# A change to a kernel

A Trainium2 kernel in raw Bass. Each change is traced through the code before it is run; then its result is given, and at the end why.

## The inputs

From the reference program:

~~~python
D_MODEL = 1024
BATCH = 1
SEQ = 256
DEPTH = 2
CHUNK = 64
EPS = 1e-6
HEAD_DIM = 64
ATTN_WIDTH = D_MODEL // 2
ATTN_HEADS = ATTN_WIDTH // HEAD_DIM
ROPE_DIM = HEAD_DIM // 4
ROPE_THETA = 500000.0
IDX_HEADS = 4
IDX_DIM = 64
IDX_SCALE = (IDX_DIM ** -0.5) * (IDX_HEADS ** -0.5)
TOPK_MAX = 256
QBLOCK = 64
CONV_WIDTH = D_MODEL // 2
CONV_GROUPS = 8
CONV_K = 3
N_BRANCH = 2
MLP_HIDDEN = 4 * D_MODEL
PROJ_SIZES = (ATTN_WIDTH, ATTN_WIDTH, ATTN_WIDTH, IDX_HEADS * IDX_DIM, IDX_DIM, IDX_HEADS,
              CONV_WIDTH, CONV_WIDTH, CONV_WIDTH, N_BRANCH * D_MODEL)
IN_COLS = sum(PROJ_SIZES)
DEPTH_2 = 1
N_HEADS_A = 8
N_KV_A = 2
GROUP_A = N_HEADS_A // N_KV_A
N_HEADS_B = 8
WINDOW = 128
WIN_BLOCK = 128
T5_BUCKETS = 32
T5_MAX_DIST = 128
GRID_W = 64
NA_ROWS = 8
NA_COLS = 16
PEER_HEADS = 8
PEER_KEYS = 128
N_EXPERTS = PEER_KEYS * PEER_KEYS
PEER_QDIM = 256
PEER_HALF = PEER_QDIM // 2
PEER_TOPK = 16
PEER_CHUNK = 128
NEG = -1e30
W_QA = N_HEADS_A * HEAD_DIM
def setup_inputs(seed=0):
    out = dict(first_inputs(seed))
    for name, value in second_inputs(seed + 1).items():
        if name != "x":
            out[name + "_2"] = value
    return out
def setup_inputs(seed=0):
    import zlib
    import numpy as np
    out = dict(_drawn_inputs(seed))
    spreads = {}
    factors = {'norm1_g_2': 4.387,
     'sink_a_2': 64.0,
     'out_norm_a_2': 58.667,
     'out_norm_b_2': 51.328,
     'final_g_2': 23.235,
     'norm2_g_2': 13.419}
    for name, (base, spread) in spreads.items():
        noise = np.random.default_rng([zlib.crc32(name.encode()), seed]).standard_normal(out[name].shape)
        drawn = base * np.exp(spread * noise) if base else spread * noise
        out[name] = __import__('jax').numpy.asarray(drawn.astype(out[name].dtype))
    for name, factor in factors.items():
        out[name] = (out[name] * factor).astype(out[name].dtype)
    return out
~~~

## The kernel

This version passes the check below. Parts that the changes do not touch are left out, as marked.

~~~python
import math
import numpy as np
from contextlib import ExitStack
import concourse.bass as bass
from concourse import mybir
F32 = mybir.dt.float32
F32R = mybir.dt.float32r
U32 = mybir.dt.uint32
ALU = mybir.AluOpType
ACT = mybir.ActivationFunctionType
AX = mybir.AxisListType
ENG = mybir.EngineType
P = 128
T, D = 256, 1024
NT, KD = T // P, D // P
LAYERS = 2
H, DH = 8, 64
W = H * DH
KW = W // P
# ... lines 20 to 26 left out
EPS = 1e-6
# ... lines 28 to 30 left out
PH, PK, PT = 8, 128, 16
# ... lines 32 to 40 left out
AHEAD = 3
# ... lines 42 to 51 left out
class Line:
    def __init__(self, eng, sem):
        self.eng, self.sem, self.n, self.seen = eng, sem, 0, {}
    def wait(self, *marks):
        for mark in marks:
            if mark is None:
                continue
            sem, value = mark
            if isinstance(value, int):
                if self.seen.get(sem.name, 0) >= value:
                    continue
                self.seen[sem.name] = value
            self.eng.wait_ge(sem, value)
    def done(self, instruction):
        instruction.then_inc(self.sem, 1)
        self.n += 1
        return self.sem, self.n
    def go(self, marks, method, *args, **kw):
        self.wait(*marks)
        return self.done(method(*args, **kw))
    def restart(self):
        self.n, self.seen = 0, {}
def build(nc, stream, x_in, gains1, gains2, gain_cols, conv_w, w_ada, b_ada, c_cols, kept_in, rope_in, na_mask_in,
          t5_in, t5_hot, rpb_pad, sinks, sub_keys, gain_out, out):
    ctx = ExitStack()
    with ctx:
        def sb(c, name, shape, dt=F32):
            return c.enter_context(nc.sbuf_tensor(name, shape, dt))
        def sem(name):
            return ctx.enter_context(nc.semaphore(name))
# ... lines 82 to 89 left out
        u_hi = sb(ctx, "u_hi", [P, KD, T], F32R)
# ... lines 91 to 94 left out
        ident, iota, iota16 = kept[:, 0:P], kept[:, P:2 * P], kept[:, 2 * P:2 * P + PT]
        st = sb(ctx, "st", [P, 10, NT])
# ... lines 97 to 100 left out
        bank = [ctx.enter_context(nc.psum_tensor(f"bank{i}", [P, 512], F32)) for i in range(8)]
# ... lines 102 to 107 left out
        s_kept, s_gain0, s_gain, s_cw, s_rope, s_c = (sem(n) for n in (
# ... lines 109 to 134 left out
        PE = Line(nc.tensor, sem("s_pe"))
        AC = Line(nc.scalar, sem("s_ac"))
        VE = Line(nc.vector, sem("s_ve"))
        lines = (PE, AC, VE)
        compute = bass.OrderedEngineSet([ENG.PE, ENG.Activation, ENG.DVE])
        V, S, M, G = nc.vector, nc.scalar, nc.tensor, nc.gpsimd
        at = {"piece": 0, "quads": 0}
        bank_marks = [[None, None], [None, None]]
        def dyn(k):
            return at["quads"] * k
        def split_hi(c):
            s = c % RING
            nc.scalar.wait_ge(landed[s], dyn(16) + 16 * (c // RING + 1))
            if c >= RING:
                nc.scalar.wait_ge(s_used, dyn(RING) + (c - RING + 1))
            nc.scalar.activation(w_hi[:, s, :], raw[:, s, :], ACT.Copy).then_inc(s_hi, 1)
# ... lines 151 to 172 left out
        def piece_b(o, rhs_hi, rhs_lo, kt=KD, parts=1, last=False, ready=None):
            s = next_piece(last)
            for part in range(parts):
                for k in range(kt):
                    if ready is not None:
                        PE.wait(*ready[k])
# ... lines 179 to 182 left out
        def two_pieces(outs, ready):
            slots = [next_piece(), next_piece()]
            n = dyn(RING) + at["piece"]
            for k in range(KD):
                PE.wait(*ready[k])
                w = slice(k * P, (k + 1) * P)
                for o, s in zip(outs, slots):
                    i = mm3(o, w_hi[:, s, w], w_lo[:, s, w], u_hi[:, k, :], u_lo[:, k, :], k == 0, k == KD - 1)
# ... lines 191 to 193 left out
        def piece_a(o, lhs, ks, width, first, final):
            s = next_piece()
            for j, k in enumerate(ks):
                for tt in range(NT):
                    lh, ll = (u[:, k, tt * P:(tt + 1) * P] for u in lhs)
                    for n in range(width // 512):
                        col = j * width + n * 512
                        last = final and j == len(ks) - 1
                        i = mm3(o[tt][n], lh, ll, w_hi[:, s, col:col + 512],
                                w_lo[:, s, col:col + 512], first and j == 0, last)
                        if last and width == D:
                            bank_marks[tt][n] = PE.done(i) if tt + n < NT else None
            m = used(i)
            if final and width == D:
                bank_marks[NT - 1][1] = m
            return m
        def run(steps):
            for _ in steps:
                pass
        norm_late, junk_mark, got_sums = [], [None], [None]
        free = {}
        def take(i):
            PE.wait(*free.get(i, ()))
        def keep_clock(b, n):
            for _ in range(n):
                M.matmul(bank[b][:, :], one_r[:, 0:1].to_broadcast([P, P]), one_r[:, 0:1].to_broadcast([P, 512]),
                         start=True, stop=True, skip_group_check=True)
        def transposes(b, sources, marks):
            take(b)
            PE.wait(*marks)
            for j, src in enumerate(sources):
                i = M.transpose(bank[b][:, j * P:(j + 1) * P], src, ident)
            return PE.done(i)
        def split_bank(src, hi, lo, mark, extra=()):
            m = AC.go((mark, *extra), S.activation, hi, src, ACT.Copy)
            return VE.go((m, mark), V.tensor_tensor, lo, src, hi.bitcast(F32), ALU.subtract), m
        def root(ss, n, m, width=1):
            v, minus_half, y, t = (ss[:, j, 0:n] for j in (1, 2, 3, 4))
            guess = ROOT_GUESS + 0.5 * math.log2(width) * 2 ** 23
            m1 = VE.go((m,), V.tensor_scalar, y.bitcast(U32), v.bitcast(U32), -0.5, guess, ALU.mult, ALU.add)
            m = VE.go((m,), V.tensor_scalar, minus_half, v, -0.5 / width, None, ALU.mult)
            VE.wait(m1)
            marks = [m] * n
            for _ in range(3):
                for i in range(n):
                    c = slice(i, i + 1)
                    marks[i] = VE.go((marks[i],), V.scalar_tensor_tensor, t[:, c], y[:, c], minus_half[:, c], y[:, c],
                                     ALU.mult, ALU.mult)
                for i in range(n):
                    c = slice(i, i + 1)
                    marks[i] = VE.go((marks[i],), V.scalar_tensor_tensor, y[:, c], t[:, c], 1.5, y[:, c],
                                     ALU.add, ALU.mult)
            return marks[n - 1]
        def squares(src, junk, row, marks, tt):
            for n in range(2):
                cols = slice(n * 512, (n + 1) * 512)
                m = AC.go((marks[tt][n], junk_mark[0]), S.activation, junk, src[:, tt, cols], ACT.Square,
# ... lines 251 to 259 stand in the diff
            if scale is None:
                m = VE.go((bank_marks[tt][n],), V.tensor_tensor, cols, cols, bank[b][:, :], ALU.add)
            else:
                m = VE.go((bank_marks[tt][n], scale[1]), V.scalar_tensor_tensor, cols, bank[b][:, :],
                          scale[0][:, tt:tt + 1], cols, ALU.mult, ALU.add)
            free[b] = (m,)
            return m
        def gain_chunk(x, gain, tt, n, *marks):
            cols = slice(n * 512, (n + 1) * 512)
            return VE.go(marks, V.tensor_tensor, xn[:, tt, cols], x[:, tt, cols], gain[:, cols], ALU.mult)
        def turn_chunk(tt, n, m, ready):
            b = (6, 7, 0, 1)[2 * tt + n]
            i = transposes(b, [xn[:, tt, k * P:(k + 1) * P] for k in range(4 * n, 4 * n + 4)], (m, (s_kept, 16)))
            rows = slice(tt * P, (tt + 1) * P)
            m1 = AC.go((i,), S.activation, u_hi[:, 4 * n:4 * n + 4, rows],
                       bank[b][:, :].rearrange("p (k n) -> p k n", k=4), ACT.Copy)
            norm_late.append((b, n, tt, m1, i, ready))
        def lower_next():
            b, n, tt, m1, i, ready = norm_late.pop(0)
            rows = slice(tt * P, (tt + 1) * P)
            m = VE.go((m1, i), V.tensor_tensor, u_lo[:, 4 * n:4 * n + 4, rows],
                      bank[b][:, :].rearrange("p (k n) -> p k n", k=4),
                      u_hi[:, 4 * n:4 * n + 4, rows].bitcast(F32), ALU.subtract)
            free[b] = (m1, m)
            ready[tt][n] = (m1, m)
        def held_pieces(count, lhs, acc, steps, whole=False, ahead=True):
            c = at["piece"]
            next_piece(not ahead)
            at["piece"] += count - 1
            for tt in range(NT):
                for n in range(2):
                    cols = slice(n * 512, (n + 1) * 512)
                    for j in range(count):
# ... lines 293 to 295 left out
                        i = mm3(acc[tt][n], *lhs(j, tt), w_hi[:, s, cols], w_lo[:, s, cols],
                                whole and j == 0, j == count - 1)
                        if tt + n == NT:
                            i.then_inc(s_used, 1)
                    bank_marks[tt][n] = PE.done(i) if tt + n < NT else (s_used, dyn(RING) + (c + count))
                    next(steps, None)
            return list(range(c + AHEAD + 1, c + AHEAD + count))
        def added_and_gained(count, lhs, acc, x, gain, scale=None):
            ready, marks, gained = [[(), ()], [(), ()]], [[None, None], [None, None]], {}
            def tile(tt, n):
                marks[tt][n] = add_chunk(x, tt, n, scale)
                gained[tt, n] = gain_chunk(x, gain, tt, n, marks[tt][n])
            def steps():
# ... lines 309 to 314 left out
                squares(x, space_junk, 5, marks, 0)
# ... lines 316 to 322 left out
            splits = held_pieces(count, lhs, acc, steps())
# ... lines 324 to 332 left out
        def acc_banks():
            for b in range(4):
                take(b)
            return [[bank[0][:, :], bank[1][:, :]], [bank[2][:, :], bank[3][:, :]]]
        SAME_GROUP = [slice(h, h + 2) for h in range(0, H, 2)]
        SAME_PARITY = [slice(h, h + 3, 2) for h in (0, 1, 4, 5)]
        def attention(tt, nk, q, k, v, bias, bias_mark, buf, o, marks, pairs, sink=None):
            p, pt = buf["p"], buf["pt"]
            mx, nm, sm, ri, es = (buf["rows"][:, j, :] for j in range(5))
            for hp in range(H // 2):
                sbank = buf["score_banks"][hp]
                take(sbank)
                PE.wait(*marks)
                for e, h in enumerate(range(H)[pairs[hp]]):
                    i = M.matmul(bank[sbank][:, e * nk:(e + 1) * nk], q(h), k(h), start=True, stop=True,
                                 skip_group_check=True)
# ... lines 349 to 366 left out
            for h in range(H):
                m1 = AC.go((m,), S.activation, p[:, h, 0:nk], p[:, h, 0:nk], ACT.Exp,
                           bias=nm[:, h:h + 1], accum_out=sm[:, h:h + 1])
# ... lines 370 to 378 left out
            for kt in range(nk // P):
                for g in range(2):
# ... lines 381 to 384 left out
                    src = bank[b][:, :].rearrange("p (h n) -> p h n", h=4)
# ... lines 386 to 395 left out
            PE.wait(*buf["pt_marks"].values())
# ... lines 397 to 410 left out
        def weave(main, side, every=1):
# ... lines 412 to 418 left out
        xn = sb(ph1, "xn", [P, NT, D])
        space = sb(ph1, "space", [P, 4, D])
# ... lines 421 to 456 left out
        nc.sync.dma_start(kept[:, :], kept_in).then_inc(s_kept, 16)
        for tt in range(NT):
# ... lines 459 to 511 left out
        def store_ada(g):
# ... lines 513 to 515 left out
            G.dma_start(ada_dram[g:g + 1, :], b_ada[g:g + 1, :], accum_op=ALU.add).then_inc(s_biased, 16)
# ... lines 517 to 525 left out
        x_marks = [[(s_x[tt], 16)] * 2 for tt in range(NT)]
# ... lines 527 to 530 left out
        PE.wait(ones)
        keep_clock(4, 3)
        PE.wait((s_gain0, 16))
# ... lines 534 to 544 left out
        for tt in range(NT):
            turn_chunk(tt, 0, gained[tt][0], u_ready)
        split_hi(0)
        for tt in range(NT):
# ... lines 549 to 555 left out
        for tt in range(NT):
            got_sums[0] = squares(x, space_junk, 5, x_marks, tt)
        for layer in range(LAYERS):
# ... lines 559 to 562 left out
            def main_part():
# ... lines 564 to 593 left out
                for tt in range(NT):
                    mv = AC.go((m, got["rm"]), S.activation, v_sb[:, tt, :], bank[tt][:, :], ACT.Copy,
                               scale=rm[:, 0, tt:tt + 1])
# ... lines 597 to 660 left out
            def rope_of(name, dst, f, parts, b):
                n = parts * T
                d = dst[:, :] if name == "ik" else dst[:, f:f + 2, :].rearrange("p a n -> p (a n)")
                PE.wait(got[name, f], (s_rope, 32))
                VE.wait((s_rope, 32))
# ... lines 666 to 675 left out
            def side_part():
# ... lines 677 to 680 left out
                diag = score[:, 0, :].rearrange("p (t n) -> p t n", t=NT)
# ... lines 682 to 687 left out
                PE.wait(m)
# ... lines 689 to 703 left out
                PE.wait(got["iwT"])
# ... lines 705 to 717 left out
                for tt in range(NT):
                    nk = (tt + 1) * P
                    PE.wait(got["iq", 0, "r"], got["ik", 0, "r"])
                    b = (2, 3)
                    for h in range(IH):
# ... lines 723 to 726 left out
                        i = M.matmul(bank[bb][:, (h // 2) * nk:(h // 2 + 1) * nk],
                                     iqT[r0:r0 + DH, h // 2, tt * P:(tt + 1) * P],
                                     ikT[r0:r0 + DH, 0:nk], start=True, stop=True,
                                     skip_group_check=True)
# ... lines 731 to 733 left out
                    for h in range(IH):
                        src = bank[b[h % 2]][:, (h // 2) * nk:(h // 2 + 1) * nk]
# ... lines 736 to 743 left out
                    src = sc
                    for r in range(TOPK // 8):
# ... lines 746 to 748 left out
                        src = dst
# ... lines 750 to 764 left out
                VE.wait((s_t5w, 16))
# ... lines 766 to 787 left out
            PE.wait(*got["o"], *got["y"])
            merged, u_marks = [], []
            def split_merged(g):
                src = cc[:, g % 2, :].rearrange("p (a n) -> p a n", a=2)
# ... lines 792 to 818 left out
            acc = acc_banks()
            held = 3
            for k in range(KD - held):
                PE.wait(*u_marks[k // 2])
                piece_a(acc, U, (k,), D, k == 0, False)
            PE.wait(*u_marks[-1], *u_marks[-2])
            VE.wait((s_gain, 48))
# ... lines 826 to 856 left out
            def ada_piece(g, k):
# ... lines 858 to 865 left out
                else:
                    nc.vector.wait_ge(s_ada, n)
                    nc.vector.scalar_tensor_tensor(total, ada_raw[:, k % ADA_RING, :], c_act[:, k:k + 1], total,
                                                   ALU.mult, ALU.add).then_inc(s_ada, 1)
            def ada_split(g):
# ... lines 871 to 873 left out
                nc.scalar.activation(ada_hi, total, ACT.Copy).then_inc(s_ahi, 1)
                nc.vector.wait_ge(s_ahi, n + 1)
                nc.vector.tensor_tensor(ada_lo, total, ada_hi.bitcast(F32), ALU.subtract).then_inc(s_alo, 1)
            def ada_sum(g):
# ... lines 878 to 880 left out
                for half in range(2):
                    cols = slice(half * 512, (half + 1) * 512)
                    M.matmul(bank[6 + half][:, :], ones, ada_hi[:, cols], start=True, stop=False,
                             skip_group_check=True)
                    i = M.matmul(bank[6 + half][:, :], ones, ada_lo[:, cols], start=False, stop=True,
                                 skip_group_check=True)
# ... lines 887 to 900 left out
            acc = acc_banks()
# ... lines 902 to 927 left out
            for b in (6, 7):
                free[b] = ((s_row, (layer + 1) * ADA_PER_LAYER),)
            last_tiles = [(a_hi, a_lo, 1), (o_hi, o_lo, 0), (o_hi, o_lo, 1)]
            last_downs = (3, lambda j, tt: [a[:, last_tiles[j][2], tt * P:(tt + 1) * P] for a in last_tiles[j][0:2]],
                          acc)
            nc.scalar.wait_ge(s_free, (layer + 1) * ADA_PER_LAYER + 1)
            if layer < LAYERS - 1:
                u_ready = added_and_gained(*last_downs, x, gains[:, layer + 1, :], mlp_scale)
                assert at["piece"] == (layer + 1) * N_LAYER
        ph1a.close()
        ph1b = ph1.enter_context(ExitStack())
        gains_b = sb(ph1b, "gains_b", [P, 2, D])
        gate1 = sb(ph1b, "gate1", [P, D])
        gcol = sb(ph1b, "gcol", [P, 2, KD])
        acol = sb(ph1b, "acol", [P, 4, KD])
        st2, sst = sb(ph1b, "st2", [P, 6, NT]), sb(ph1b, "sst", [P, 2, 6, NT])
        mx_hi, mx_lo = sb(ph1b, "mx_hi", [P, KD, T], F32R), sb(ph1b, "mx_lo", [P, KD, T], F32R)
# ... lines 945 to 952 left out
        qbT = sb(ph1b, "qbT", [P, KW, T])
        hT = sb(ph1b, "hT", [P, 4, T])
        og, junk = sb(ph1b, "og", [P, 2, W]), sb(ph1b, "junk", [P, 2, W])
# ... lines 956 to 965 left out
        def load_column(j, g, done):
            G.dma_start(acol[:, j, :], ada_dram[g:g + 1, :].rearrange("a (k p) -> p (a k)", p=P),
                        allow_slow_non_contiguous=True).then_inc(done, 16)
# ... lines 969 to 971 left out
        for n in range(ADA_PER_LAYER * KD):
# ... lines 973 to 982 left out
            if n == 2 * KD + 3:
                G.dma_start(gains_b[:, :, :], gains2.partition_broadcast(P)).then_inc(s_gain2, 16)
            if n % KD == 3 and n > KD:
                store_ada((LAYERS - 1) * ADA_PER_LAYER + n // KD - 1)
        store_ada(ADA_GROUPS - 1)
        G.wait_ge(s_biased, 16 * ADA_GROUPS)
        G.dma_start(gate1[:, :], ada_dram[2:3, :].partition_broadcast(P).rearrange(
            "p a n -> p (a n)")).then_inc(s_ada2, 16)
        for j, g in ((2, 3), (3, 4)):
            load_column(j, g, s_ada2)
        ada_norm1, ada_rest = (s_ada1, 16 * 2), (s_ada2, 16 * 3)
        got = {}
# ... lines 995 to 1010 stand in the diff
                    if e:
                        m = AC.go((i, scaled, *old), S.activation, hT[:, k % 4, :], bank[b][:, e * T:(e + 1) * T],
                                  ACT.Identity, bias=acol[:, 2 * j, k:k + 1], scale=acol[:, 2 * j + 1, k:k + 1])
                    else:
# ... lines 1015 to 1026 stand in the diff
        scaled = column_scale(0, ada_norm1)
        x_marks, g_marks = [[None, None], [None, None]], [[None, None], [None, None]]
        def sum_of(tt, n):
            cols = slice(n * 512, (n + 1) * 512)
# ... lines 1031 to 1068 stand in the diff
                                  st2[:, 3, tt:tt + 1], gains_b[:, 0, :], ALU.mult, ALU.mult)
        def masked(n):
            c = BIAS_W // GRID_W
            bb = bias_b[:, 2 * n:2 * n + 2, :].rearrange("p h (q c) -> p (h q) c", c=GRID_W)
            got["bias_b"] = VE.go(((s_na, 16 * (1 + 2 * H)),), V.tensor_tensor, bb, bb,
                                  na_mask[:, :].unsqueeze(1).to_broadcast([P, 2 * c, GRID_W]), ALU.add)
        bufs = [{**buf, "score_banks": (0, 1), "turn_banks": (6, 0)},
                {"p": p2, "pt": xn[:, :, :].rearrange("p t (h n) -> p t h n", h=H), "rows": rows2,
                 "score_banks": (2, 3), "turn_banks": (7, 2)}]
        def unit(tt, kind, q, k, v, bias, bias_mark, o, ready, order, turn_banks, limit=None):
            own = bufs[tt]
            p, pt = own["p"], own["pt"]
            mx, nm, sm, ri, es = (own["rows"][:, j, :] for j in range(5))
            for hp, heads in enumerate(order):
                sbank = own["score_banks"][hp % 2]
                take(sbank)
                PE.wait(*(got[name] for name in ready[hp]))
                for e, h in enumerate(range(H)[heads]):
                    i = M.matmul(bank[sbank][:, e * T:(e + 1) * T], q(h), k(h), start=True, stop=True,
                                 skip_group_check=True)
                m = PE.done(i)
                m = VE.go((m, *bias_mark, own.get("p_free")), V.scalar_tensor_tensor, p[:, heads, :],
                          bank[sbank][:, :].rearrange("p (a n) -> p a n", a=2), DH ** -0.5, bias(heads),
                          ALU.mult, ALU.add)
                free[sbank] = (m,)
# ... lines 1094 to 1097 left out
            else:
# ... lines 1099 to 1101 left out
                e_m = VE.go((m,), V.tensor_tensor, es, limit, nm, ALU.add)
            yield
            for h in range(H):
                m1 = AC.go((m,), S.activation, p[:, h, :], p[:, h, :], ACT.Exp, bias=nm[:, h:h + 1],
                           accum_out=sm[:, h:h + 1])
                if h == H // 2 - 1:
                    yield
            if limit is not None:
                e_m = AC.go((e_m,), S.activation, es, es, ACT.Exp)
                m = VE.go((m1, e_m), V.tensor_tensor, sm, sm, es, ALU.add)
# ... lines 1112 to 1115 left out
            marks = []
            for kt in range(NT):
                for g in range(2):
                    b = turn_banks[g]
                    i = transposes(b, [p[:, h, kt * P:(kt + 1) * P] for h in range(4 * g, 4 * g + 4)], (m1,))
                    dst = pt[:, kt, 4 * g:4 * g + 4, :]
                    src = bank[b][:, :].rearrange("p (h n) -> p h n", h=4)
                    if g:
                        m = VE.go((i, own.get("pt_free")), V.tensor_copy, dst, src)
                    else:
                        m = AC.go((i, own.get("pt_free")), S.activation, dst, src, ACT.Copy)
                    free[b] = (m,)
                    marks.append(m)
                own["p_free"] = i
                yield
            b = turn_banks[0]
            take(b)
            PE.wait(*marks, got[("vat", "vb")[kind]])
            for h in range(H):
                for kt in range(NT):
                    i = M.matmul(bank[b][:, h * DH:(h + 1) * DH], pt[:, kt, h, :], v(kt, h),
                                 start=kt == 0, stop=kt == NT - 1, skip_group_check=True)
            i = PE.done(i)
            own["pt_free"] = i
            m = VE.go((i, r_m, own.get("o_read")), V.tensor_tensor, o.rearrange("p (h d) -> p h d", h=H),
# ... lines 1141 to 1148 stand in the diff
            own["og_free"] = i
            rows = slice(tt * P, (tt + 1) * P)
            m2, m1 = split_bank(bank[b][:, :].rearrange("p (k n) -> p k n", k=KW),
                                mx_hi[:, kind * KW:(kind + 1) * KW, rows],
# ... lines 1153 to 1160 stand in the diff
                tt, 0, lambda h: qT[(h // 4) * DH:(h // 4 + 1) * DH, h % 4, tt * P:(tt + 1) * P],
                lambda h: kaT[(h // 4) * DH:(h // 4 + 1) * DH, :],
                lambda kt, h: va[:, kt, (h // 4) * DH:(h // 4 + 1) * DH],
                lambda heads: bias_a[:, heads, P * (1 - tt):P * (1 - tt) + T], ((s_t5b, 16), (s_sink, 16)),
                o_sb[:, tt, :], [("ka", ("qa", 0)), (("qa", 0),), (("qa", 2),), (("qa", 2),)],
                [slice(h, h + 2) for h in (0, 4, 2, 6)], (6, 0) if tt == 0 else (7, 2), sink[:, :])
        def unit_b(tt):
            return unit(
                tt, 1, lambda h: qbT[(h % 2) * DH:(h % 2 + 1) * DH, h // 2, tt * P:(tt + 1) * P],
                lambda h: kT[(h % 2) * DH:(h % 2 + 1) * DH, h // 2, :],
                lambda kt, h: v_sb[:, kt, h * DH:(h + 1) * DH],
                lambda heads: bias_b[:, heads, P * (1 - tt):P * (1 - tt) + T], (got.get("bias_b"),),
                ob_sb[:, tt, :], [(("qb", 1),), (("qb", 1),), (("qb", 3),), (("qb", 3),)],
                SAME_PARITY, (6, 4) if tt == 0 else (7, 5))
        def turned_va():
            take(7)
            PE.wait(got["va"])
            for tt in range(NT):
                i = M.transpose(bank[7][:, tt * P:(tt + 1) * P], vaT[:, tt * P:(tt + 1) * P], ident)
            i = PE.done(i)
            got["vat"] = VE.go((i,), V.tensor_copy, va[:, :, :].rearrange("p a n -> p (a n)"),
                               bank[7][:, 0:NT * P])
            free[7] = (got["vat"],)
        def evicted(b, dst, n, m):
            m = AC.go((m,), S.activation, dst, bank[b][:, 0:n], ACT.Copy)
            free[b] = (m,)
            return m
        def project():
            take(4), take(5)
            m, _ = two_pieces([bank[4][:, 0:T], bank[5][:, 0:T]], h_ready)
            got["ka"] = evicted(4, kaT[:, :], T, m)
            yield
            for f in (0, 2):
                b = 5 if f == 0 else 4
                if f:
                    take(b)
# ... lines 1197 to 1201 left out
            take(5)
# ... lines 1203 to 1205 left out
            for f in range(KW):
                b = 4 + f % 2
                take(b)
# ... lines 1209 to 1211 left out
                AC.go((m,), S.activation, kT[:, f, :], bank[b][:, 0:T], ACT.Copy)
                m = AC.go((m,), S.activation, qbT[:, f, :], bank[b][:, T:2 * T], ACT.Copy)
                free[b] = (m,)
                got["qb", f] = m
                yield
            take(4), take(5)
            for g in range(KD // 2):
                m = piece_a([[bank[4][:, :]], [bank[5][:, :]]], U, (2 * g, 2 * g + 1), 512,
                            g == 0, g == KD // 2 - 1)
                if g < KD // 2 - 1:
                    yield
            for tt in range(NT):
                mv = AC.go((m,), S.activation, v_sb[:, tt, :], bank[4 + tt][:, :], ACT.Copy)
                free[4 + tt] = (mv,)
            got["vb"] = mv
            yield
        def branch_scales(kind, tiles):
# ... lines 1229 to 1248 stand in the diff
            x_marks[tt][n] = m
# ... lines 1250 to 1256 stand in the diff
                turned_va()
            if n < 4:
                masked(n)
            if n == 4:
# ... lines 1261 to 1314 stand in the diff
        sel = sb(ctx, "sel", [P, 3, T])
        GROUP = 4
        rows_a = sb(ctx, "rows_a", [P, 2, GROUP, P])
        fresh = sb(ctx, "fresh", [P, 2, T])
        rows_b = [a[:, :, :].rearrange("p a (e n) -> p (a e) n", n=P) for a in (a_hi, a_lo)]
        qhT = Z[:, 0:N_QUERY * T].rearrange("p (f t) -> p f t", t=T)
        skT = Z[:, N_QUERY * T:N_QUERY * (T + PK)].rearrange("p (f n) -> p f n", n=PK)
        at_tail = [PH * SEL_PIECES * T]
        def tail(n):
            at_tail[0] += n
            assert at_tail[0] <= PK * T
            return Z[:, at_tail[0] - n:at_tail[0]]
        scores = tail(PH * 4 * PK).rearrange("p (h n) -> p h n", h=PH)
        hs, hs2, cand, cand2, eq = tail(512), tail(512), tail(512), tail(512), tail(512)
        val = tail(64).rearrange("p (a n) -> p a n", a=4)
        idx = tail(64).rearrange("p (a n) -> p a n", a=4)
        idxf = tail(64).rearrange("p (t s n) -> p t s n", t=2, s=2)
        pick = tail(64).rearrange("p (a n) -> p a n", a=2)
        pick_hl, pick_f = tail(64), tail(64)
        best = tail(NT * P).rearrange("p (t n) -> p t n", t=NT)
        rowcol = tail(2 * NT * P).rearrange("p (s t n) -> p s t n", s=2, t=NT)
        smx = tail(2 * NT * PH).rearrange("p (a n) -> p a n", a=2)
        AC.wait((s_park, 16))
        VE.wait((s_park, 16))
        take(4), take(5)
        pair = two_pieces([bank[4][:, 0:T], bank[5][:, 0:T]], h2_ready)
        for f in range(2):
            m = AC.go((pair[f],), S.activation, qhT[:, f, :], bank[4 + f][:, 0:T], ACT.Copy)
# ... lines 1343 to 1349 stand in the diff
            m = AC.go((m,), S.activation, qhT[:, f:f + 2, :].rearrange("p a n -> p (a n)"),
                      bank[b][:, :], ACT.Copy)
            free[b] = (m,)
        PE.wait(m, (s_sk, 16))
        for h in range(PH):
            b = h % 4
            take(b)
            for tt in range(NT):
                for side in range(2):
                    i = M.matmul(bank[b][:, (2 * tt + side) * PK:(2 * tt + side + 1) * PK],
                                 qhT[:, 2 * h + side, tt * P:(tt + 1) * P], skT[:, 2 * h + side, :],
                                 start=True, stop=True, skip_group_check=True)
            t = PE.done(i)
            m = VE.go((t,), V.tensor_copy, scores[:, h, :], bank[b][:, :])
            free[b] = (m,)
        take(0), take(1), take(2), take(3), take(4), take(5)
        VE.wait(m)
# ... lines 1367 to 1374 left out
        def top16(rows_of, m):
            m0 = [m] * len(rows_of)
            for r in range(2):
                half = slice(8 * r, 8 * r + 8)
                if r:
                    for a, (src, spare, v, ix) in enumerate(rows_of):
                        m0[a] = CH.go((m0[a],), V.match_replace, spare, v[:, 0:8], src, TAKEN)
                for a, (src, spare, v, ix) in enumerate(rows_of):
                    m0[a] = CH.go((m0[a],), V.max, v[:, half], spare if r else src)
                for a, (src, spare, v, ix) in enumerate(rows_of):
                    m = CH.go((m0[a],), V.max_index, ix[:, half], v[:, half], spare if r else src)
                yield
            got["chain"] = m
        def select(h):
# ... lines 1389 to 1396 left out
            for tt in range(NT):
                m = CH.go((m,), V.tensor_tensor,
                          cand[:, tt * 256:(tt + 1) * 256].rearrange("p (i j) -> p i j", j=PT),
                          v4[:, tt, 0, :].unsqueeze(2).to_broadcast([P, PT, PT]),
                          v4[:, tt, 1, :].unsqueeze(1).to_broadcast([P, PT, PT]), ALU.add)
# ... lines 1402 to 1445 left out
        def weigh():
# ... lines 1447 to 1456 left out
            PE.wait(m)
# ... lines 1458 to 1471 left out
        AC.wait(scores_read)
        weave(ups2(), weigh())
        AC.wait(got["sel"])
        VE.wait(got["sel"])
# ... lines 1476 to 1494 left out
        def maps(g):
            q = g % 2
            M.wait_ge(s_eq, 2 * g + 2)
            M.wait_ge(s_hs, g + 1)
            if g >= 2:
                M.wait_ge(s_m, g - 1)
                M.wait_ge(s_kept_g, g - 1)
# ... lines 1502 to 1507 left out
        def keep(g, n):
            S.wait_ge(s_g, g + 1)
            S.activation(by_tile[:, n:PK, tokens(g)], map_of(g, slice(n, PK)), ACT.Copy).then_inc(s_kept_g, 1)
        def apply(g, n):
# ... lines 1512 to 1514 left out
            V.tensor_tensor(zt, zt, map_of(g, slice(0, n)), ALU.mult).then_inc(s_m, 1)
        def up_into_maps(step, tile, kept_groups, new):
            q, cut = tile % 2, T - GROUP * kept_groups
            M.wait_ge(s_z, tile + 1)
# ... lines 1519 to 1560 left out
        M.wait_ge(s_z, PK + 1)
        keep_clock(4, 7)
        def apply_last(tiles):
            V.wait_ge(s_g, groups)
            zt = by_tile[:, tiles, tokens(groups - 1)]
            V.tensor_tensor(zt, zt, map_of(groups - 1, tiles), ALU.mult).then_inc(s_m, 1)
# ... lines 1567 to 1570 left out
        def weighted(q, tile, read, hi=a_hi, lo=a_lo):
# ... lines 1572 to 1574 left out
            S.activation(hi[:, q, :], zj, ACT.Copy).then_inc(s_ah, 1)
            V.wait_ge(s_ah, tile + 1)
            V.tensor_tensor(lo[:, q, :], zj, hi[:, q, :].bitcast(F32), ALU.subtract).then_inc(s_al, 1)
        def expert_down(q, tile, first=False, last=False):
            weighted(1 - q, tile + 1, dyn(RING) + at["piece"])
            s = next_piece()
            M.wait_ge(s_al, tile + 1)
# ... lines 1582 to 1587 left out
        acc = [[bank[0][:, :], bank[1][:, :]], [bank[2][:, :], bank[3][:, :]]]
# ... lines 1589 to 1593 left out
        quads, piece = at["quads"], at["piece"]
# ... lines 1595 to 1611 left out
        M.wait_ge(s_al, PK)
        VE.wait((s_back, 48))
        marks, done = [[None, None], [None, None]], {}
        spare = Z[:, (2 * NT + 2) * D:(2 * NT + 2) * D + 512]
        def ends():
            for tt in range(NT):
                for n in range(2):
# ... lines 1619 to 1622 left out
                    done["squares"] = AC.go((m, done.get("squares")), S.activation, spare, xr[:, tt, cols], ACT.Square,
                                            accum_out=st[:, 5 + n, tt:tt + 1])
# ... lines 1625 to 1632 left out
        for tt in range(NT):
            for n in range(2):
                cols = slice(n * 512, (n + 1) * 512)
                if n:
                    m1 = AC.go((m, marks[tt][n]), S.activation, yo[:, tt, cols], yo[:, tt, cols], ACT.Copy,
                               scale=st[:, 3, tt:tt + 1])
# ... lines 1639 to 1755 left out
~~~

## The check

Each version is built for the chip and then run in the instruction-level simulator with its race detector on. The run must end, and the outputs must be finite and agree with the reference within bounds. A version can fail by a data race, a semaphore race, a deadlock, NaN or inf, wrong values, a read of memory that it has not written, or a refusal by the build. The simulator fills memory that was never written with NaN and refuses most reads of bytes that still belong to an earlier tile.

## Change 1, to the kernel above

~~~diff
--- before.py
+++ after.py
@@ -251,9 +251,10 @@
                           accum_out=st[:, row + n, tt:tt + 1])
                 junk_mark[0] = m
             return m
-        def token_roots(m):
-            m = VE.go((m,), V.scalar_tensor_tensor, st[:, 1, :], st[:, 5, :], D * EPS, st[:, 6, :], ALU.add, ALU.add)
-            return root(st, NT, m, D)
+        def token_roots(m, tiles=slice(0, NT)):
+            m = VE.go((m,), V.scalar_tensor_tensor, st[:, 1, tiles], st[:, 5, tiles], D * EPS, st[:, 6, tiles],
+                      ALU.add, ALU.add)
+            return root(st[:, :, tiles], tiles.stop - tiles.start, m, D)
         def add_chunk(x, tt, n, scale=None):
             b = 2 * tt + n
             cols = x[:, tt, n * 512:(n + 1) * 512]
@@ -995,16 +996,29 @@
         def column_scale(j, side):
             return VE.go((side, (s_gain2, 32)), V.scalar_tensor_tensor, acol[:, 2 * j + 1, :],
                          acol[:, 2 * j + 1, :], 1.0, gcol[:, j, :], ALU.add, ALU.mult)
-        def modulated_to_u(src, marks, scaled, j):
+        diag = space[:, 3, 0:NT * P].rearrange("p (t n) -> p t n", t=NT)
+        def diagonal(tt, r):
+            return VE.go((r, (s_kept, 16)), V.tensor_scalar, diag[:, tt, :], ident, st[:, 3, tt:tt + 1], None, ALU.mult)
+        def turn_scaled(src, tt, banks, *marks):
+            PE.wait(*marks)
+            done = []
+            for g, b in enumerate(banks):
+                if tt == 0:
+                    take(b)
+                for e in range(2):
+                    k = 2 * g + e
+                    i = M.matmul(bank[b][:, e * T + tt * P:e * T + (tt + 1) * P], src[:, tt, k * P:(k + 1) * P],
+                                 diag[:, tt, :], start=True, stop=True, skip_group_check=True)
+                done.append(PE.done(i))
+            return done
+        def modulated_to_u(turned, banks, scaled, j):
             ready, late, marks_b = [], [], []
             VE.wait(scaled)
             def lower_tile(k, m, m1):
                 ready.append((m1, VE.go((m, m1), V.tensor_tensor, u_lo[:, k, :], hT[:, k % 4, :],
                                         u_hi[:, k, :].bitcast(F32), ALU.subtract)))
-            for g in range(KD // 2):
-                b = (6, 7, 0, 1)[g]
-                i = transposes(b, [src[:, tt, k * P:(k + 1) * P] for k in (2 * g, 2 * g + 1) for tt in range(NT)],
-                               marks)
+            for g, b in enumerate(banks):
+                i = turned[g]
                 for e in range(2):
                     k = 2 * g + e
                     old = ready[k - 4] if k >= 4 else ()
@@ -1015,12 +1029,18 @@
                         m = VE.go((i, *old), V.tensor_scalar, hT[:, k % 4, :],
                                   bank[b][:, e * T:(e + 1) * T], acol[:, 2 * j + 1, k:k + 1],
                                   acol[:, 2 * j, k:k + 1], ALU.mult, ALU.add)
+                    if k:
+                        m1 = AC.go((m,), S.activation, u_hi[:, k, :], hT[:, k % 4, :], ACT.Copy)
+                    else:
+                        m1 = AC.go((i, scaled), S.activation, u_hi[:, 0, :], bank[b][:, 0:T], ACT.Identity,
+                                   bias=acol[:, 2 * j, 0:1], scale=acol[:, 2 * j + 1, 0:1])
+                        marks_b.append(m1)
                     marks_b.append(m)
-                    m1 = AC.go((m,), S.activation, u_hi[:, k, :], hT[:, k % 4, :], ACT.Copy)
                     late.append((k, m, m1))
                     if len(late) > 1:
                         lower_tile(*late.pop(0))
-                free[b] = tuple(marks_b[-2:])
+                free[b] = tuple(marks_b)
+                marks_b.clear()
             lower_tile(*late.pop(0))
             return ready
         space_lo = [space[:, 0, 0:512], space[:, 2, 0:512]]
@@ -1031,38 +1051,46 @@
             x_marks[tt][n] = add_chunk(x, tt, n, mlp_scale)
             g_marks[tt][n] = VE.go((x_marks[tt][n], (s_gain2, 32)), V.tensor_tensor, xn[:, tt, cols],
                                    x[:, tt, cols], gains_b[:, 0, cols], ALU.mult)
+        def both_roots(tt):
+            c = slice(tt, tt + 1)
+            VE.wait(junk_mark[0])
+            m1 = VE.go((junk_mark[0],), V.tensor_tensor, st[:, 0, c], st[:, 5, c], st[:, 6, c], ALU.add)
+            m = VE.go((junk_mark[0],), V.tensor_tensor, st[:, 9, c], st[:, 7, c], st[:, 8, c], ALU.add)
+            m1 = VE.go((m1,), V.tensor_scalar, st2[:, 1, c], st[:, 0, c], 1.0 / D, EPS, ALU.mult, ALU.add)
+            m = VE.go((m,), V.tensor_scalar, st[:, 4, c], st[:, 9, c], 1.0 / D, None, ALU.mult)
+            m = VE.go((m, m1), V.scalar_tensor_tensor, st[:, 1, c], st2[:, 1, c], EPS, st[:, 4, c],
+                      ALU.mult, ALU.add)
+            return diagonal(tt, root(st[:, :, c], 1, m)), m1
+        diags = [None, None]
         def sums():
             for tt in range(NT):
                 for n in range(2):
+                    if tt and n:
+                        split_hi(first_split)
                     sum_of(tt, n)
                     square_of(x, 5, x_marks, tt, n)
-                    if tt + n < NT:
-                        square_of(xn, 7, g_marks, tt, n)
+                    square_of(xn, 7, g_marks, tt, n)
+                    if tt and not n:
+                        diags[0], _ = both_roots(0)
                     yield
         def square_of(src, row, marks, tt, n):
             cols = slice(n * 512, (n + 1) * 512)
             junk_mark[0] = AC.go((marks[tt][n], junk_mark[0]), S.activation, space_lo[0], src[:, tt, cols], ACT.Square,
                                  accum_out=st[:, row + n, tt:tt + 1])
             return junk_mark[0]
+        first_split = at["piece"] + AHEAD + 1
         splits = held_pieces(*last_downs, sums())
+        assert splits[0] == first_split and len(splits) == 2
+        turn_banks = (6, 7, 0, 1)
+        turn_scaled(xn, 0, turn_banks, diags[0], *g_marks[0])
         take(5)
-        keep_clock(5, 28)
-        m = VE.go((g_marks[1][1],), V.scalar_tensor_tensor, space_lo[1], xn[:, 1, 512:], 1.0, xn[:, 1, 512:],
-                  ALU.mult, ALU.mult, accum_out=st[:, 8, 1:2])
-        VE.wait(m, junk_mark[0])
-        m1 = VE.go((m,), V.tensor_tensor, st[:, 0, :], st[:, 5, :], st[:, 6, :], ALU.add)
-        m = VE.go((m,), V.tensor_tensor, st[:, 9, :], st[:, 7, :], st[:, 8, :], ALU.add)
-        m1 = VE.go((m1,), V.tensor_scalar, st2[:, 1, :], st[:, 0, :], 1.0 / D, EPS, ALU.mult, ALU.add)
-        m = VE.go((m,), V.tensor_scalar, st[:, 4, :], st[:, 9, :], 1.0 / D, None, ALU.mult)
-        m = VE.go((m, m1), V.scalar_tensor_tensor, st[:, 1, :], st2[:, 1, :], EPS, st[:, 4, :],
-                  ALU.mult, ALU.add)
-        both, mean_mark = root(st, NT, m), m1
-        split_hi(splits[0]), split_hi(splits[1])
-        m = VE.go((both, *g_marks[0]), V.tensor_scalar, xn[:, 0, :], xn[:, 0, :], st[:, 3, 0:1], None, ALU.mult)
-        m1 = AC.go((both, *g_marks[1]), S.activation, xn[:, 1, :], xn[:, 1, :], ACT.Copy, scale=st[:, 3, 1:2])
+        keep_clock(5, 14)
+        split_hi(splits[1])
         split_lo(splits[0])
-        h_ready = modulated_to_u(xn, (m, m1), scaled, 0)
+        diags[1], mean_mark = both_roots(1)
+        turned = turn_scaled(xn, 1, turn_banks, diags[1], *g_marks[1])
         split_lo(splits[1])
+        h_ready = modulated_to_u(turned, turn_banks, scaled, 0)
         U = (u_hi, u_lo)
         def own_scale(tt, r):
             got["r1", tt] = VE.go((r, *g_marks[tt]), V.scalar_tensor_tensor, x[:, tt, :], x[:, tt, :],
@@ -1141,8 +1169,12 @@
                       bank[b][:, :].rearrange("p (h d) -> p h d", h=H),
                       ri.unsqueeze(2).to_broadcast([P, H, DH]), ALU.mult)
             free[b] = (m,)
+            got["squares", kind, tt] = AC.go((m,), S.activation, junk[:, tt, :], o, ACT.Square,
+                                             accum_out=sst[:, kind, 0, tt:tt + 1])
+            yield
             cols = slice(kind * W, (kind + 1) * W)
-            og_m = VE.go((m, own.get("og_free")), V.tensor_tensor, og[:, tt, :], o, gains_b[:, 1, cols], ALU.mult)
+            og_m = VE.go((m, got["r", kind, tt], own.get("og_free")), V.scalar_tensor_tensor, og[:, tt, :], o,
+                         sst[:, kind, 3, tt:tt + 1], gains_b[:, 1, cols], ALU.mult, ALU.mult)
             yield
             b = turn_banks[1]
             i = transposes(b, [og[:, tt, c * P:(c + 1) * P] for c in range(KW)], (og_m,))
@@ -1153,8 +1185,6 @@
                                 mx_lo[:, kind * KW:(kind + 1) * KW, rows], i)
             free[b] = (m1, m2)
             got["mixed", kind, tt] = (m1, m2)
-            got["squares", kind, tt] = AC.go((m,), S.activation, junk[:, tt, :], o, ACT.Square,
-                                             accum_out=sst[:, kind, 0, tt:tt + 1])
             yield
         def unit_a(tt):
             return unit(
@@ -1229,20 +1259,16 @@
             marks = [got["squares", kind, tt] for tt in range(NT)[tiles]]
             m = VE.go(marks, V.tensor_scalar, sst[:, kind, 1, tiles], sst[:, kind, 0, tiles], 1.0 / W, EPS,
                       ALU.mult, ALU.add)
-            return root(sst[:, kind, :, tiles], len(marks), m)
-        def out_pieces(kind):
-            acc = acc_banks()
-            for tt in range(NT):
-                PE.wait(*got["mixed", kind, tt])
-            for k in range(kind * KW, (kind + 1) * KW):
-                piece_a(acc, (mx_hi, mx_lo), (k,), D, k % KW == 0, k % KW == KW - 1)
-                yield
-        def add_branch(kind, r, tt, n):
+            m = root(sst[:, kind, :, tiles], len(marks), m)
+            for tt in range(NT)[tiles]:
+                got["r", kind, tt] = m
+        def out_piece(k):
+            piece_a(acc, (mx_hi, mx_lo), (k,), D, k == 0, False)
+        def add_out(tt, n):
             cols = slice(n * 512, (n + 1) * 512)
-            b = (2 * tt + n, (4, 6, 0, 1)[2 * tt + n])[kind]
-            m = VE.go((bank_marks[tt][n], r, ada_rest, got.get(("hT", n))), V.scalar_tensor_tensor,
-                      added[:, n, :], bank[b][:, :], sst[:, kind, 3, tt:tt + 1], gate1[:, cols],
-                      ALU.mult, ALU.mult)
+            b = 2 * tt + n
+            m = VE.go((bank_marks[tt][n], ada_rest, got.get(("hT", n))), V.tensor_tensor, added[:, n, :], bank[b][:, :],
+                      gate1[:, cols], ALU.mult)
             free[b] = (m,)
             m = VE.go((m, got["r1", tt]), V.tensor_tensor, x[:, tt, cols], x[:, tt, cols], added[:, n, :], ALU.add)
             got["hT", n] = m
@@ -1250,7 +1276,7 @@
         added = hT[:, :, :].rearrange("p (n a) m -> p n (a m)", n=2)
         main, a0, a1, b0, b1 = project(), unit_a(0), unit_a(1), unit_b(0), unit_b(1)
         beside = {3: (a0,), 4: (a1,), 5: (a0,), 6: (a1, a0), 7: (a0, a1), 8: (a1,), 9: (a0,),
-                  10: (a1, a0), 11: (a1, a0), 12: (a1, b0), 13: (a0, a1), 14: (a1, b0), 15: (b1, b0),
+                  10: (a1, a0), 11: (a1, a0), 12: (a1, b0), 13: (a0, a1), 14: (a0, a1, b0), 15: (b1, b0),
                   16: (b1,), 17: (b0, b1)}
         for n, _ in enumerate(main):
             if n == 5:
@@ -1261,54 +1287,63 @@
                 r1_mark = root(st2, NT, mean_mark)
             if n in (5, 6):
                 own_scale(n - 5, r1_mark)
+            if n == 13:
+                branch_scales(0, slice(0, NT))
             for u in beside.get(n, ()):
                 next(u, None)
         for u in (a0, a1):
             run(u)
-        r_a = branch_scales(0, slice(0, NT))
-        outs = out_pieces(0)
-        for side in ((b0,), (b1,), (b0,), (b1, b0)):
-            next(outs)
+        acc = acc_banks()
+        for tt in range(NT):
+            PE.wait(*got["mixed", 0, tt])
+        for k, side in enumerate(((b0,), (b1,), (b0, b1, b0))):
+            out_piece(k)
             for u in side:
-                next(u, None)
-        next(b1, None)
-        next(b0, None)
-        add_branch(0, r_a, 0, 0), add_branch(0, r_a, 0, 1)
+                next(u)
+        next(b1)
+        branch_scales(1, slice(0, 1))
+        next(b0)
+        next(b1)
+        run(b0)
+        branch_scales(1, slice(1, 2))
+        next(b1)
+        out_piece(KW - 1)
         split(at["piece"] + AHEAD)
-        next(b1, None)
-        r_b = [None, None]
         scaled = column_scale(1, ada_rest)
+        q_splits = [at["piece"] + AHEAD + 1 + j for j in range(3)]
         def branch_sums():
-            add_branch(0, r_a, 1, 0), add_branch(0, r_a, 1, 1)
-            r_b[0] = branch_scales(1, slice(0, 1))
-            yield
+            add_out(0, 0)
             run(b1)
+            square_of(x, 5, x_marks, 0, 0)
+            yield
+            add_out(0, 1)
+            square_of(x, 5, x_marks, 0, 1)
             PE.wait(*got["mixed", 1, 1])
-            take(0), take(1)
-            add_branch(1, r_b[0], 0, 0), add_branch(1, r_b[0], 0, 1)
-            squares(x, space_lo[0], 5, x_marks, 0)
-            yield
-            r_b[1] = branch_scales(1, slice(1, 2))
-            add_branch(1, r_b[1], 1, 0)
-            yield
-            add_branch(1, r_b[1], 1, 1)
+            yield
+            add_out(1, 0)
+            square_of(x, 5, x_marks, 1, 0)
+            split_hi(q_splits[0]), split_hi(q_splits[1])
+            diags[0] = diagonal(0, token_roots(junk_mark[0], slice(0, 1)))
+            yield
+            add_out(1, 1)
+            square_of(x, 5, x_marks, 1, 1)
             yield
         PE.wait(*got["mixed", 1, 0])
-        take(4), take(6)
         splits = held_pieces(KW, lambda j, tt: [u[:, KW + j, tt * P:(tt + 1) * P] for u in (mx_hi, mx_lo)],
-                             [[bank[4][:, :], bank[6][:, :]], [bank[0][:, :], bank[1][:, :]]], branch_sums(), whole=True, ahead=False)
-        split_hi(splits[0]), split_hi(splits[1])
+                             acc, branch_sums(), ahead=False)
+        assert splits == q_splits
+        turn_banks = (6, 7, 2, 3)
+        turn_scaled(x, 0, turn_banks, diags[0], *x_marks[0])
+        take(5)
+        keep_clock(5, 14)
         split_lo(splits[0])
-        take(5)
-        keep_clock(5, 24)
-        m = squares(x, space_lo[0], 5, x_marks, 1)
+        m = token_roots(junk_mark[0], slice(1, 2))
         S.dma_start(x_dram.rearrange("t p d -> p t d"), x[:, :, :]).then_inc(s_park, 16)
         split_hi(splits[2])
-        m = token_roots(m)
-        m1 = AC.go((m, *x_marks[1]), S.activation, xn[:, 1, :], x[:, 1, :], ACT.Copy, scale=st[:, 3, 1:2])
-        m = VE.go((m,), V.tensor_scalar, xn[:, 0, :], x[:, 0, :], st[:, 3, 0:1], None, ALU.mult)
+        diags[1] = diagonal(1, m)
+        turned = turn_scaled(x, 1, turn_banks, diags[1], *x_marks[1])
         split_lo(splits[1])
-        h2_ready = modulated_to_u(xn, (m, m1), scaled, 1)
+        h2_ready = modulated_to_u(turned, turn_banks, scaled, 1)
         split_lo(splits[2])
         ph1.close()
         Z = sb(ctx, "Z", [P, PK * T])
@@ -1343,7 +1378,7 @@
             free[4 + f] = (m,)
         S.dma_start(skT, sub_keys).then_inc(s_sk, 16)
         for f in range(2, N_QUERY, 2):
-            b = 4 + (f // 2) % 2
+            b = 4 + (f // 2) % 2 if f > 2 else 6
             take(b)
             piece_b([bank[b][:, 0:T]], *U)
             m = piece_b([bank[b][:, T:2 * T]], *U)
~~~

### Trace

1. Hunks in order.
 - `token_roots` takes a `tiles` slice (`st` rows 1, 5, 6, then `root`).
 - `diag` is `space[:, 3, 0:256]`. `diagonal` writes it on VE, and `turn_scaled` multiplies `src` by it into four banks.
 - `modulated_to_u` takes finished banks. Tile k=0 of `u_hi` comes straight from PSUM on AC, and `marks_b` is cleared per bank.
 - `both_roots(tt)` works per tile, `sums` takes in `split_hi(first_split)`, and the first turn uses banks 6, 7, 0, 1.
 - `unit` squares `o` earlier, yields once more, and folds `got["r", kind, tt]` into `og`.
 - `branch_scales` stores marks. `out_piece` and `add_out` accumulate both branches in banks 0-3.
 - `beside[14]` gains a0, the tail is rescheduled, the second turn uses 6, 7, 2, 3, and query f=2 uses bank 6.

2. `token_roots` and `root`. With `tiles=slice(1, 2)`, `st[:, :, tiles]` is [P,10,1] and `root` takes `ss[:, j, 0:1]`. The default gives width 2 as before. For n=1 `marks[0]` is returned, the last write of row 3 for that column. `diagonal` waits for it before using `st[:, 3, tt:tt + 1]` as its scalar.

3. Does `turn_scaled` compute the old values? The output at partition d, column t' is the sum over t of `src[t, d]` * `diag[t, t']`, that is `src[t', d]` * r. Columns e*256 + tt*128 match the reader's `e * T:(e + 1) * T`. Every matmul is a complete group with `start=True`. The Trainium skill's PSUM page says `first_mm` clears bits, not data, so tile 0's columns survive tile 1's start. Both operands are F32 in SBUF and the output is PSUM, which is legal.

4. First tail. At tt=1, n=0, `both_roots(0)` waits `junk_mark[0]`, an AC mark after all of tile 0's squares (rows 5-8). Row 4 is read into row 1 before `root` reuses it as `t`, through chained marks. `mean_mark` is tile 1's VE count, later than tile 0's, so it covers both columns of `st2`. The removed VE square of `xn[:, 1, 512:]` is now AC's `square_of(xn, 7, ...)`, writing the same `st[:, 8, 1:2]`.

5. Could `split_hi(first_split)` hang AC? Let c be the piece at entry: `first_split` = c+4, equal to `splits[0]`. The step runs after the (1,1) matmuls of all three pieces are issued, and these carry the `s_used` increments. They do not need this split, so AC's wait is met. `split_hi(splits[1])` follows, keeping the order c+4, c+5.

6. Banks of the first turn. `take(0)` and `take(1)` wait for the adds of tile 0, and 6, 7 wait on `s_row`. Only tt=0 takes. Nothing between the two calls writes these banks, since `keep_clock(5, 14)` goes to bank 5. The returned marks are those of the second call, so a reader sees both tiles finished.

7. Is `space[:, 3]` shared with a unit's buffer? The binding of `buf["pt"]` is left out. Suppose it overlaps: every `pt` write waits for `i` of a later PE transpose, and the tensor page says matmuls finish in program order, so `diag` has been read. The second `diagonal` comes after `run(b0)`, whose VE output waited for the PV matmul's `i`. The same `i` protects `xn` as the other unit's `pt`. Uses of that row by the layers are partly unseen.

8. k=0 in `modulated_to_u`. VE writes `hT[:, 0, :]` while AC reads the same bank 6 columns. Is that a conflict? The PSUM page does count simultaneous reads by two engines in one bank as a collision on silicon. In the unchanged lines, VE's e=0 and AC's e=1 already read one bank on the same `i`, in a version that passes this check, so the check evidently does not fault two readers. PE is kept out: `marks_b` holds m1, m of k=0 and m of k=1 before `free[b]` is set. `lower_tile` waits `(m, m1)`. Any last-bit difference between AC's and VE's affine goes into `u_lo`. For k=4, `ready[0]` covers the VE read of `hT[:, 0, :]`.

9. Does `got["r", ...]` exist at each read? a0 is advanced at 3, 5, 6, 7, 9, 10, 11 (seven times), then 13 and 14. a1 is advanced at 4, 6, 7, 8, 10, 11, 12 (seven), then 13 and 14. `branch_scales(0)` runs at 13 before the eighth. b0 has 12, 14, 15, 17, then k=0 and twice at k=2: seven, then `branch_scales(1, slice(0, 1))`, then the eighth. b1 has 15, 16, 17, k=1, k=2, `next(b1)`, `next(b1)`: seven, then its scale, then the eighth. All four agree on squares at the seventh. The printed yields before it are four (row maximum, half of exp, kt=0, kt=1); lines 1094-1097 and 1112-1115 are unseen and would have to hold two. The ninth reaches the end, so bare `next` is not exhausted under that count.

10. Branch algebra. `og` is now `o` * r * gain, so the projection of both halves sums directly and `add_out` needs only the gate. `out_piece(0)` starts banks 0-3, pieces 1-3 continue, and `held_pieces` with `whole=False` adds four and stops at j=3. Do units overwrite the accumulators meanwhile? a0 and a1 are run out before `acc_banks()`. b units use (6, 4) and (7, 5) after scores, and their advances before the accumulators (four and three) are unchanged. `PE.wait` on mixed 0 covers the first half; mixed 1,0 is waited before the held pieces, mixed 1,1 before tile 1.

11. `branch_sums`. c is the piece after `out_piece(3)`, and `split` makes c+3. `q_splits` = c+4, c+5, c+6, equal to the returned range. Two of them are issued at step (1,0), before the (1,1) matmuls. If AC must wait for `s_used` there, PE still proceeds: its remaining matmuls use pieces c to c+3, already split, and mixed 1,1 precedes the AC wait in AC's queue. `diagonal(0)` needs only the earlier square. No cycle follows.

12. `added` overlays `hT`. The second `modulated_to_u` writes `hT` after `i`, and that turn waited `x_marks[1]`, the VE instruction that last read `added`. `junk[:, tt, :]` is rewritten by b after VE waited a's squares in `branch_scales` and AC then waited VE.

13. Second turn and end. `take(2)` and `take(3)` wait for the adds of tile 1. `x_dram` is stored after AC waited every `x_marks` entry in `square_of`. `Z` overlays `x`, but `qhT` writes wait for `pair`, PE marks later than the turn.

14. Bank 6 for f=2: `take(6)` waits `modulated_to_u`. The later `PE.wait(m, (s_sk, 16))` uses the last AC eviction, which is after f=2's, so users of bank 6 without a `take` are still ordered.

15. Nothing traced ends in a failure. The riskiest new access is `diag` in `space` row 3, closed on the printed lines by the PE marks that each `pt` write and unit output wait for. The hidden yields and row 3's earlier users remain the uncertainty. The forecast is that the changed kernel passes.

Verdict before the run: it passes the check (chance of passing: 82 in 100).

### Result

The version failed with a data race.

~~~text
PsumBankConflict: PSUM bank conflict (core 0): Activation READ(bank6) and the earlier DVE READ(bank6) both use PSUM bank 6, partitions 0-31, and nothing orders them: the earlier instruction is DVE instruction #947 and engine Activation is only synchronized with DVE instructions through #945.
Prior Instruction I-7927 : DVE TensorScalarPtr wait:S[s_pe]>=91 out=[dt.float32@hT_set:[[1024, 128], [1, 256]]] in=[dt.float32@bank6_set:[[512, 128], [1, 256]], dt.float32@acol_set+8:[[32, 128], [1, 1]], dt.float32@acol_set:[[32, 128], [1, 1]]] op0=AluOpType.mult reverse0=False op1=AluOpType.add reverse1=False apply_transpose=False is_tensor_scalar_addr=False is_scalar_tensor_tensor=False is_tensor_tensor_scan=False negate_second_output=False  update:S[s_ve]++1
Current Instruction I-7929 : ACT Activation wait:S[s_pe]>=91 out=[dt.float32r@u_hi_set:[[2048, 128], [1, 256]]] in=[dt.float32@bank6_set:[[512, 128], [1, 256]], dt.float32@acol_set:[[32, 128], [1, 1]], dt.float32@acol_set+8:[[32, 128], [1, 1]], 0] func=ActivationFunctionType.Identity  update:S[s_ac]++1
~~~

## Trying a fix

I-7927 is DVE instruction #947, the `V.tensor_scalar` for k=0; I-7929 is the new Activation read of the same bank 6 columns into `u_hi[:, 0, :]`. The `acol_set+8` scale is row 1, so this is the first call, j=0. Both wait only for `s_pe` >= 91, and Activation knows DVE through #945. Step 8 took the unchanged e=1 read as precedent, but the old k=0 copy waited `m`, which put the later Activation read of e=1 behind DVE. The new `AC.go((i, scaled), ...)` dropped that wait and left both Activation reads of bank 6 unordered. This repair orders DVE's read first. Waiting `m` in this one line does so for both, in both calls, and keeps the direct PSUM read. For k>0 the copy already waits `m`.

~~~diff
--- before.py
+++ after.py
@@ -1033,5 +1033,5 @@
                         m1 = AC.go((m,), S.activation, u_hi[:, k, :], hT[:, k % 4, :], ACT.Copy)
                     else:
-                        m1 = AC.go((i, scaled), S.activation, u_hi[:, 0, :], bank[b][:, 0:T], ACT.Identity,
+                        m1 = AC.go((i, m, scaled), S.activation, u_hi[:, 0, :], bank[b][:, 0:T], ACT.Identity,
                                    bias=acol[:, 2 * j, 0:1], scale=acol[:, 2 * j + 1, 0:1])
                         marks_b.append(m1)
~~~

Activation now starts its k=0 read only after DVE's read has completed, and its e=1 read follows in queue order. The DVE instruction waits for the PE mark and `scaled`, neither of which needs this Activation instruction, so no cycle arises. Banks, tiles and counts stay as they were. The remaining risk is a fault in the later attention schedule or second turn, hidden so far; their printed orders hold, but some yields are left out. Chance of passing: 84 in 100.

The patched version passed the check.

The run confirms that waiting for `m` at k=0 orders the bank 6 reads, and the check found no second fault behind them; the patched version was not run on a chip. The patch cures the race. It gives up the overlap of the two k=0 reads but keeps AC's direct read. The reverse order would also do: issue AC's read first, let VE wait for `m1`, and let AC's k=1 read wait for `m`.

## Why change 1 failed

The deciding rule is in the Trainium skill's PSUM page: two engines may not touch one bank × quadrant at once, and two reads count. Before the change, AC's k=0 copy read `hT` in SBUF and waited for VE's mark, and AC's in-order queue kept its k=1 bank read behind that wait.

A chip run would be at risk too: one semaphore value releases both reads, and that page measured overlapping ScalarE and VectorE reads as a collision whose readers mostly get wrong data.

The trace in hindsight. Step 8 went wrong. It raised the exact pair, cited the collision rule, and then closed it with "VE's e=0 and AC's e=1 already read one bank on the same `i`". It took those reads for unordered and inferred that "the check evidently does not fault two readers".

The removed line `m1 = AC.go((m,), S.activation, u_hi[:, k, :], hT[:, k % 4, :], ACT.Copy)` shows otherwise, since it stood in AC's queue between the two reads. Listing the waits that left with it at k=0 would have shown AC holding only `i` and `scaled`. The patched version puts `m` back among them.

Step 8's `marks_b` argument keeps PE out but orders nothing between AC and VE. Step 15 then named `diag` as the riskiest access; the bank 6 read was the riskier one.

To carry over. When an AC instruction that waited for a VE mark is replaced by one that reads the same PSUM bank directly, check what still orders the two engines' reads, including later AC reads that relied on the old wait through the queue. Accesses by two different engines to one bank × quadrant, two reads included, can collide when nothing orders them.
